# A change to a kernel

A Trainium2 kernel in raw Bass. Each change is traced through the code before it is run; then its result is given, and at the end why.

## The inputs

From the reference program:

~~~python
D_MODEL = 1024
BATCH = 1
SEQ = 256
DEPTH = 1
D_MIX = D_MODEL
D_CONV = D_MIX // 2
D_RET = D_MIX - D_CONV
N_RET_HEADS = 4
RET_HEAD_DIM = D_RET // N_RET_HEADS
CONV_WIDTH = 31
CHUNK = 128
D_FF = ((8 * D_MODEL // 3 + 255) // 256) * 256
D_PLE = 256
ROPE_BASE = 10000.0
EPS = 1e-6
D_IN = 2 * D_CONV + 4 * D_RET
DEPTH_2 = 2
GRID_W = 64
CTX_LEN = 256
N_MIXERS = 2
HEAD_DIM = 64
DA_HEADS = D_MODEL // (2 * HEAD_DIM)
NA_HEADS = D_MODEL // HEAD_DIM
NA_WIN_ROWS = 8
NA_WIN_COLS = 16
D_FF_2 = ((8 * D_MODEL + 3 * 256 - 1) // (3 * 256)) * 256
ROPE_THETA = 10000.0
Q_BLOCK = 128
_drawn_inputs = setup_inputs
def setup_inputs(seed=0):
    out = dict(first_inputs(seed))
    for name, value in second_inputs(seed + 1).items():
        if name != "x":
            out[name + "_2"] = value
    return out
def setup_inputs(seed=0):
    import zlib
    import numpy as np
    out = dict(_drawn_inputs(seed))
    spreads = {}
    factors = {'mix_pre_norm': 4.377,
     'conv_dw_b': 4.599,
     'conv_ln_w': 8.0,
     'conv_ln_b': 8.0,
     'mix_post_norm': 7.416,
     'ffn_pre_norm': 7.502,
     'ffn_post_norm': 8.0,
     'ple_post_norm': 8.0,
     'ada_b_2': 4.408,
     'norm_mix_2': 8.0,
     'norm_ffn_2': 5.067,
     'da_lambda_q1_2': 7.526,
     'da_lambda_k1_2': 8.0,
     'da_subln_2': 8.0,
     'na_rpb_2': 200.0,
     'norm_final_2': 23.274}
    for name, (base, spread) in spreads.items():
        noise = np.random.default_rng([zlib.crc32(name.encode()), seed]).standard_normal(out[name].shape)
        drawn = base * np.exp(spread * noise) if base else spread * noise
        out[name] = __import__('jax').numpy.asarray(drawn.astype(out[name].dtype))
    for name, factor in factors.items():
        out[name] = (out[name] * factor).astype(out[name].dtype)
    return out
~~~

## The kernel

This version passes the check below. Parts that the changes do not touch are left out, as marked.

~~~python
from contextlib import ExitStack
import numpy as np
import concourse.bass as bass
from concourse import mybir
F32 = mybir.dt.float32
F32R = mybir.dt.float32r
BF16 = mybir.dt.bfloat16
ALU = mybir.AluOpType
ACT = mybir.ActivationFunctionType
AX_X = mybir.AxisListType.X
P = 128
D = 1024
KT = D // P
SEQ = 256
NT = 2 * SEQ
FF = 2816
FT = FF // P
EPS = 1e-6
HALF = 4
SLOTS = 4
CONV_W = 31
# ... lines 22 to 24 left out
NA_H = 16
# ... lines 26 to 32 left out
        self.name, self.step0, self.steps, self.pair0 = name, step0, steps, pair0
        self.per_pair = 3 if name.startswith("dn") else 1
        self.body = 1 if name == "pp" else 2 * self.per_pair
        self.iters = steps // self.body
        self.pairs = 0 if name == "pp" else steps // self.per_pair
def plan():
    out, step, pair = {}, 0, 0
    for name, steps in PHASES:
# ... lines 41 to 44 left out
PH, STEPS = plan()
# ... lines 46 to 52 left out
CHUNKS, CHUNK = 4, 6
# ... lines 54 to 57 left out
    j, m, half = n // CHUNK, n % CHUNK // 2, n % 2
# ... lines 59 to 62 left out
XL_COUNT = {"m0": 6 * KT, "f0": 8 * KT, "m1": 10 * KT, "f1": 11 * KT}
# ... lines 64 to 75 left out
ADA_UNITS = 6 * D // P
ADA_SLOTS = 4
GU_LOOP = 7
ADA_WOVEN = {"out": (1, 2, 0, 2), "gu": (1, 2, 2, 2 * GU_LOOP), "gx": (3, 4, 2 + 2 * GU_LOOP, 3 * (PH["gu"].iters - GU_LOOP))}
# ... lines 80 to 85 stand in the diff
    ADA_WOVEN[_n] = (_per, _slots, _at, _per * PH[_n].pairs)
    _at += _per * PH[_n].pairs
ADA_EARLY = ADA_WOVEN["gu0"][2]
# ... lines 89 to 91 left out
def section(l, part):
    return KT * ([0, 1, 4, 2, 3, 5][part] if l == 0 else part)
def last_tenant(name, s):
    last = None
    for other, (_, slots, a0, units) in ADA_WOVEN.items():
        if other == name:
            return last
        if s < slots:
            last = max(a for a in range(a0, a0 + units) if (a - a0) % slots == s)
# ... lines 101 to 106 left out
def build(nc, wall, wada, cond, xin, pin, par, tab, tab_ret, tab_rope, tab_mask, rpb, out):
    with ExitStack() as ctx:
        sems = {}
        def S(name):
            if name not in sems:
                sems[name] = ctx.enter_context(nc.semaphore(name))
            return sems[name]
# ... lines 114 to 119 left out
        def at(name, shape, offset, dt=F32):
            size = 4 * int(np.prod(shape[1:]))
            assert offset + size <= base + arena_bytes, (name, offset + size - base - arena_bytes)
            return nc.alloc_sbuf_tensor_at(name, shape, dt, offset=offset)
        def sb(name, shape, dt=F32):
            o = cursor[0]
            cursor[0] = (o + 4 * int(np.prod(shape[1:])) + 31) // 32 * 32
            return at(name, shape, o, dt)
# ... lines 128 to 138 left out
        xh, xl = xhl[:, 0, :, :], xhl[:, 1, :, :]
# ... lines 140 to 142 left out
        wh = sb("wh", [P, SLOTS, HALF, 256], F32R)
        wl = sb("wl", [P, SLOTS, HALF, 256], F32R)
        rstd_at = cursor[0]
        rstd = sb("rstd", [P, SEQ])
        rcol = sb("rcol", [P, NT // P])
        ones = sb("ones", [P, P])
        ident = sb("ident", [P, P])
        mod = sb("mod", [P, 2, 48, 2])
        gsc = sb("gsc", [P, 2, 2, KT, 2])
# ... lines 152 to 157 stand in the diff
        prm_at = (big_at + BIG + 31) // 32 * 32
        prm = at("prm", [P, NPAR], prm_at)
        sq = at("sq", [P, KT, NT], xs_at)
# ... lines 161 to 166 stand in the diff
        r = Region(big_at, BIG)
        u = r.take("u", [P, 16, SEQ])
        vb = r.take("vb", [P, 2, 512])
# ... lines 170 to 210 left out
        bias = r.take("bias", [P, 2, NA_H, SEQ])
# ... lines 212 to 218 left out
        ps = ctx.enter_context(nc.psum_tensor("ps", [P, 8, 512], F32))
        landed = [S(f"landed{k}") for k in range(SLOTS)]
        hi_ready, lo_ready = S("hi_ready"), S("lo_ready")
        units_done = S("units_done")
        ada_landed = [S(f"ada_landed{k}") for k in range(ADA_SLOTS)]
        ada_used = S("ada_used")
        bank_free = S("bank_free")
# ... lines 226 to 239 left out
        sq_turned = at("sq_turned", [P, SEQ, KT], y_at)
        pre_acc = (y[:, 5, SEQ:NT], y[:, 6, SEQ:NT])
        def raw_tile(k):
# ... lines 243 to 248 stand in the diff
        def ada_slot(name, s):
            return ada_late[:, s, :] if name in ("gu0", "dn0") else ada[:, s, :]
        rstd_ps, sums_ps, acc_ps = ps[:, 4, :], ps[:, 7, 0:NT // P], ps[:, 7, SEQ:NT]
# ... lines 252 to 256 left out
        def run(eng, ph, body, peel=0):
            if ph.iters - peel > 1:
                with eng.Fori(0, ph.iters - peel) as i:
                    body(i)
            elif ph.iters - peel == 1:
                body(0)
            for i in range(ph.iters - peel, ph.iters):
                body(i)
        def pair_done(eng, ph, i, pair):
            late = 1 if ph.name == "out" and pair == 0 else 0
            eng.wait_ge(units_done, i * (2 * ph.body) + (2 * ph.step0 + 2 * ph.per_pair * (pair + 1) + late + SLOTS))
        def steps(eng, iters, per, depth, step):
# ... lines 269 to 284 left out
        class Link:
# ... lines 286 to 291 left out
            def steps(self, iters, per, depth, links, step):
# ... lines 293 to 345 left out
                def body(i, moved):
                    for s in range(n):
                        if name == "gu0" and isinstance(i, int):
                            for u_ in ((0, 1, 2, 3, 4, 5), ())[i] if s == 0 else ((), (6, 7))[i] if s == 2 else ():
                                load(u0 + u_, (u0 + u_) % SLOTS)
                        else:
                            load(i * n + (u0 + s), (u0 + s) % SLOTS, i * n + (u0 + s - back))
                        if name == "gu0" and isinstance(i, int):
                            turn = (((), (), (0, 1), (2, 3)), ((), (0, 1), (), (2, 3)))[i][s]
                        elif name == "gu0":
                            turn = ((), (0,), (1,), (2, 3))[s]
                        elif name == "gu" and isinstance(i, int):
                            for s_ in ((), (0,), (1,), (2,))[s]:
                                load_ada("gx", 0, 3 * (i - GU_LOOP) + s_)
                            continue
                        else:
                            turn = range(s * a // n, (s + 1) * a // n)
                        for s_ in turn:
                            load_ada(name, i, s_, moved)
# ... lines 365 to 452 left out
        def _(pool):
# ... lines 454 to 532 left out
            for i in range(KT // 2):
                for b in range(2):
# ... lines 535 to 541 left out
                    for c, src in parts:
                        ins = nc.gpsimd.tensor_tensor(qksl[:, b, c], src, qks[:, b, c].bitcast(F32), ALU.subtract)
# ... lines 544 to 546 left out
        def _(act):
            def high(u_, n, slot):
                act.wait_ge(landed[slot], n * 16)
                act.wait_ge(units_done, u_ + 1)
                nc.scalar.activation(wh[:, slot, :, :], raw[:, slot, :, :], ACT.Copy).then_inc(hi_ready, 1)
# ... lines 552 to 560 left out
            def second_step(ph):
                for half in range(2):
                    u_ = 2 * (ph.step0 + 1) + half
                    high(u_, u_ // SLOTS + 1, u_ % SLOTS)
            def stream_only(ph, peel=0):
                def body(i):
                    for j in range(ph.body):
                        high_step(ph, i, j)
                run(act, ph, body, peel)
            preloads = [0]
            def preload(func):
                if preloads[0]:
                    act.wait_ge(S("preloaded"), preloads[0])
                nc.scalar.activation(idle[:], eps[:], func).then_inc(S("preloaded"), 1)
                preloads[0] += 1
            def root(name, n, t0=0):
                act.wait_ge(S("sum_ready"), NORMS.index(name) + 1)
                nc.scalar.activation(rcol[:, t0 // P:n // P], sums(name)[:, t0 // P:n // P], ACT.Sqrt, scale=1.0 / D,
                                     bias=eps[:, 0:1]).then_inc(S("root_ready"), 1)
            def square_pair(ph, name, n, p, src=None):
# ... lines 581 to 587 left out
                elif n == NT and p == 3:
                    for o in range(2):
                        if o == 0:
                            act.wait_ge(S("tile_ready"), 1 + (name == "m1"))
                        else:
                            act.wait_ge(bank_free, ph.pair0 + p + 3)
                        nc.scalar.activation(new[:, o, :], src[:, 2 * p + o, 0:n], ACT.Square).then_inc(S("sq_new"), 1)
                    return
                else:
# ... lines 597 to 611 stand in the diff
                    if h_count is not None:
                        act.wait_ge(S("h_ready"), h_count + k + 1)
                    nc.scalar.activation(sq[:, k, t0:n], src[:, k, t0:n], ACT.Square).then_inc(S("sq_ready"), 1)
                    if between and k in between:
                        between[k]()
                root(name, n, t0)
            def split(sem, count0, src, n, scale=None, between=None):
                for k in range(KT):
                    if between and k in between:
                        between[k](k // 2)
# ... lines 622 to 634 stand in the diff
                    nc.scalar.activation(xh[:, k, c * SEQ:c * SEQ + SEQ], src(k) if callable(src) else src[:, k, :],
                                         ACT.Identity,
                                         bias=mod[:, l, section(l, 0) + k, c:c + 1]).then_inc(S("xh_ready"), 1)
# ... lines 638 to 640 left out
            def high_tiles(tiles):
                for k in tiles:
                    act.wait_ge(S("xr_ready"), k + 1)
                    nc.scalar.activation(xh[:, k, 0:SEQ], raw_tile(k), ACT.Copy).then_inc(S("xh_ready"), 1)
            def square_tiles(tiles):
                for k in tiles:
                    act.wait_ge(S(f"x_in{k // HALF}"), 16)
# ... lines 648 to 663 left out
            def condition_to(banks, parts=(0, 1)):
                for c in parts:
                    nc.scalar.activation(banks[c], csb[:, c, :].rearrange("p (a b) -> p a b", a=2), ACT.Copy)\
                        .then_inc(S("cond_psum"), 1)
# ... lines 668 to 696 left out
            for j in range(2):
# ... lines 698 to 709 left out
                for t in range(2):
                    ins = nc.scalar.activation(vb[:, t, 256 * j:256 * j + 256], ps[:, 2 * j, 256 * t:256 * t + 256], ACT.Copy,
                                               scale=rcol[:, t:t + 1])
# ... lines 713 to 732 left out
            for c in range(CONV_T):
                nc.scalar.activation(mix[:, c, :], cy[:, c, :], ACT.Silu, scale=par_ap("ln_w", c, 1),
                                     bias=par_ap("ln_b", c, 1)).then_inc(S("mix_conv"), 1)
# ... lines 736 to 744 left out
            nc.scalar.activation(pth[:], ptf[:], ACT.Copy).then_inc(S("p_hi"), 1)
# ... lines 746 to 755 left out
            def take_pp(pair):
                if pair < 3:
                    act.wait_ge(S("pp_ready"), pair + 1)
                else:
                    act.wait_ge(units_done, PP0 + 2 + SLOTS)
                nc.scalar.activation(ppo[:, 2 * pair:2 * pair + 2, :],
                                     ps[:, PP_BANKS[pair], :].rearrange("p (a b) -> p a b", a=2), ACT.Copy).then_inc(S("pp_taken"), 1)
            take_pp(0)
            norm("fpre1", h, SEQ, 0, between={5: lambda: take_pp(1)})
            split("xr_ready", KT, y, SEQ, None, {1: lambda k: take_pp(2)})
# ... lines 766 to 773 stand in the diff
                        pair_done(act, ph, i, j)
                        act.wait_ge(S("f_lo"), i * 2 + (f0 + j + 1))
                        if split:
# ... lines 777 to 783 stand in the diff
                        settled(act)
# ... lines 785 to 795 stand in the diff
            stream_summed(PH["dn"], "fpost1", SEQ)
            second_step(PH["pg"])
            split("h_ready", KT, h, SEQ)
# ... lines 799 to 819 left out
            for l in range(2):
# ... lines 821 to 839 left out
                if l == 0:
                    def exps(w):
# ... lines 842 to 845 left out
                        for m in range(2):
                            for t in range(1 if k3 < 2 else 2):
                                c = slice(0, 512) if k3 < 2 else slice(t * 256, t * 256 + 256)
                                nc.scalar.activation(e2[:, q, m, c], ps[:, b + m, c], ACT.Exp, scale=0.125,
                                                     bias=sm[:, r6, 2 * t + m:2 * t + m + 1],
# ... lines 851 to 871 left out
                    def out_high(b, t):
                        act.wait_ge(S("o_t"), 4 * b + t + 1)
                        nc.scalar.activation(xh[:, 4 * b:4 * b + 4, t * P:t * P + P],
                                             ps[:, 4 + t, :].rearrange("p (a b) -> p a b", a=4), ACT.Copy,
                                             scale=par_ap("subln")).then_inc(S("oh_ready"), 1)
# ... lines 877 to 904 left out
                else:
# ... lines 906 to 911 left out
                    def out_high(b):
                        for t in range(2):
                            act.wait_ge(S("no_t"), 2 * b + t + 1)
                            nc.scalar.activation(xh[:, 4 * b:4 * b + 4, t * P:t * P + P].rearrange("p a (r c) -> p a r c", c=64),
                                                 ps[:, t + 2 * b, :].rearrange("p (a r c) -> p a r c", a=4, c=64)[:, :, :, ::-1],
                                                 ACT.Copy).then_inc(S("oh_ready"), 1)
                    def step(i, w):
# ... lines 919 to 922 left out
                        if live(i, w, KT // 2, 4):
# ... lines 924 to 926 left out
                            for m in range(2):
                                nc.scalar.activation(e1[:, q, m, :], ps[:, 2 * q + m, :], ACT.Exp, bias=sm1[:, w, 2 + m:3 + m],
                                                     accum_out=sm1[:, w, 4 + m:5 + m]).then_inc(S("ne_ready"), 1)
# ... lines 930 to 938 stand in the diff
                            preload(ACT.Silu)
                        u_ = 2 * (PH["gu0"].step0 + 1) + half
                        high(u_, u_ // SLOTS + 1, u_ % SLOTS)
                gate_up(PH[f"gu{l}"], n, FT * (l + 1))
                stream_summed(PH[f"dn{l}"], ("m1", "final")[l], n, h)
        @block.tensor
        def _(pe):
            def unit_ready(ph, i, j, half):
                c = 2 * (ph.step0 + j) + half
                pe.wait_ge(lo_ready, i * (2 * ph.body) + (c + 1 + SLOTS))
                return c % SLOTS
            def banks_ready(ph, i, pair):
                pe.wait_ge(bank_free, i * 2 + (ph.pair0 + pair + 1))
            def three(o, wa, wb, xa, xb, start, stop):
                nc.tensor.matmul(o, wa, xa, start=start, stop=False, skip_group_check=True)
                nc.tensor.matmul(o, wa, xb, start=False, stop=False, skip_group_check=True)
                return nc.tensor.matmul(o, wb, xa, start=False, stop=stop, skip_group_check=True)
            def joined(o, wa, wb, k):
# ... lines 957 to 965 stand in the diff
                        for half in range(2):
                            slot = unit_ready(ph, i, j, half)
                            k0 = 2 * HALF * (j % ph.per_pair) + HALF * half
                            for o in range(2):
                                c = slice(o * P, o * P + P)
                                if within and isinstance(i, int) and (i, j) == (0, 0) and (half, o) in within:
# ... lines 972 to 978 stand in the diff
                                        mm = joined(ps[:, 2 * pair + o, :], wh[:, slot, kk, c], wl[:, slot, kk, c], k)
                                        continue
                                    mm = three(tile_bank(pair, o, n, wide), wh[:, slot, kk, c], wl[:, slot, kk, c],
                                               a[:, k, 0:n], b[:, k, 0:n], k == 0 and (n == NT or wide or o == 0), k == ktiles - 1)
# ... lines 983 to 988 stand in the diff
                def body(i):
                    for j in range(2):
                        if j:
                            within()
                        banks_ready(ph, i, j)
                        for half in range(2):
                            slot = unit_ready(ph, i, j, half)
                            for t in range(tiles):
                                o = ps[:, 2 * j + t // 2, (t % 2) * 256:(t % 2) * 256 + 256]
                                for kk in range(HALF):
                                    k = HALF * half + kk
                                    xa, xb = xh[:, k, t * P:t * P + P], xl[:, k, t * P:t * P + P]
                                    s0, s1_ = k == 0 and t % 2 == 0, k == KT - 1
                                    nc.tensor.matmul(o, xa, wh[:, slot, kk, :], start=s0, stop=False, skip_group_check=True)
                                    nc.tensor.matmul(o, xb, wh[:, slot, kk, :], start=False, stop=False, skip_group_check=True)
                                    mm = nc.tensor.matmul(o, xa, wl[:, slot, kk, :], start=False, stop=s1_,
                                                          skip_group_check=True)
                            mm.then_inc(units_done, 1)
                run(pe, ph, body)
            def wide_tokens(ph, within):
                for n in range(8):
                    u_, block, quarter = V1 + n, n // 4, n % 4
                    pe.wait_ge(lo_ready, u_ + 1 + SLOTS)
                    for t in range(4):
                        if n == 0 and t % 2 == 0:
                            pe.wait_ge(bank_free, ph.pair0 + 1 + t // 2)
# ... lines 1015 to 1034 left out
            def norm_sum(name, n, t0=0, waiting=(0, 0, 0), beside=None, behind=None):
# ... lines 1036 to 1248 left out
            for l in range(2):
# ... lines 1250 to 1361 left out
                else:
# ... lines 1363 to 1399 left out
                    def step(i, w):
                        first = isinstance(i, int) and i == 0
# ... lines 1402 to 1407 left out
                        if first and w == 2:
                            pe.wait_ge(bank_free, PH["wo1"].pair0 + 2)
# ... lines 1410 to 1414 left out
                    steps(pe, KT // 2, 4, 3, step)
                    pe.wait_ge(S("no_taken"), 2 + NA_H)
                    turn_out(1)
# ... lines 1418 to 1424 stand in the diff
        @block.vector
        def _(dve):
            link = Link(dve, "dve_link")
            V = nc.vector
# ... lines 1429 to 1435 stand in the diff
                if name in SPREAD:
                    dve.wait_ge(S("rstd_ready"), SPREAD.index(name) + 1)
            def lagged(first, then, lag):
# ... lines 1439 to 1443 left out
            def scale_in(src, n, gain):
                def scaled(k):
                    V.tensor_tensor(y[:, k, 0:n], src[:, k, 0:n], rstd_ps[:, 0:n], ALU.mult).then_inc(S("xr_ready"), 1)
                def low(k):
                    xh_count[0] += 1
                    dve.wait_ge(S("xh_ready"), xh_count[0])
# ... lines 1450 to 1467 stand in the diff
                t = slice(c * SEQ, c * SEQ + SEQ)
                tiles, lows = list(tiles), list(lows)
                for n_ in range(max(len(tiles), len(lows))):
                    for k in tiles[n_:n_ + 1]:
                        if callable(to) and k >= 4:
                            dve.wait_ge(S("xl_ready"), 4 * KT + k - 4 + 1)
                        V.scalar_tensor_tensor(to(k) if callable(to) else to[:, k, :], h[:, k, t], gsc[:, l, 0, k, c:c + 1], rstd_ps[:, t],
                                               ALU.mult, ALU.mult).then_inc(S("xr_ready"), 1)
                    for k in lows[n_:n_ + 1]:
# ... lines 1477 to 1479 left out
                        dve.wait_ge(S("xh_ready"), xh_count[0])
                        V.scalar_tensor_tensor(xl[:, k, t], to(k) if callable(to) else to[:, k, :], mod[:, l, section(l, 0) + k, c:c + 1],
                                               xh[:, k, t].bitcast(F32), ALU.add, ALU.subtract).then_inc(S("xl_ready"), 1)
            mod_flat = mod[:].rearrange("p l t c -> p (l t) c")
            def condition(name, i, j, rows=None):
                if name not in ADA_WOVEN:
                    return
                per, slots, a0, _ = ADA_WOVEN[name]
                late = name in ("gu0", "dn0")
                dve.wait_ge(S("cond_psum"), 4 if late else 2)
                both = csb_late if late else csb_ps
                for s in range(per * j, per * j + per) if rows is None else rows:
                    dve.wait_ge(ada_landed[s % slots],
                                i * (16 * 2 * per // slots) + 16 * (slot_tenants(name, s % slots) + s // slots + 1))
                    at_ = bass.ds(i * (2 * per) + (a0 + s), 1)
                    dve.wait_ge(ada_used, i * (2 * per) + (a0 + s + ADA_SLOTS))
                    junk = unread[:].rearrange("p (a b) -> p a b", a=2)
                    unit = ada_slot(name, s % slots).rearrange("p (a b) -> p a b", a=2)
                    V.scalar_tensor_tensor(junk, unit, 1.0, both[0], ALU.mult, ALU.mult,
                                           accum_out=mod_flat[:, at_, 0]).then_inc(S("ada_half"), 1)
                    dve.wait_ge(S("ada_half"), i * (2 * per) + (a0 + s + 1))
                    ins = V.scalar_tensor_tensor(junk, unit, 1.0, both[1], ALU.mult, ALU.mult,
                                                 accum_out=mod_flat[:, at_, 1])
                    ins.then_inc(ada_used, 1)
            def modulation(l, parts, gains):
                last_row = l * ADA_UNITS + max(section(l, part) for part in parts) + KT
                dve.wait_ge(ada_used, last_row + ADA_SLOTS)
                for part in parts:
                    rows = mod[:, l, section(l, part):section(l, part) + KT, :]
                    ins = V.tensor_tensor(rows, rows, par_ap("ada_b", l * ADA_UNITS + KT * part, KT).unsqueeze(2)
# ... lines 1510 to 1560 left out
            def take(ph, n, dst):
                def body(i):
                    for j in range(2):
                        pair_done(dve, ph, i, j)
                        V.tensor_scalar(dst[:, bass.ds(i * 4 + 2 * j, 2), 0:n], pair_banks(j, n), 1.0, None, ALU.mult)\
                            .then_inc(bank_free, 1)
                run(dve, ph, body)
            def take_summed(ph, dst, norm):
                for p in range(4):
# ... lines 1570 to 1575 left out
                    dve.wait_ge(S("sq_new"), 8 * list(SUMMED).index(norm) + 2 * p + 2)
                    V.tensor_scalar(dst[:, 2 * p:2 * p + 2, 0:SEQ], pair_banks(p % 2, SEQ), 1.0, None, ALU.mult)\
                        .then_inc(bank_free, 1)
                    if ph.name == "out" and p == 1:
                        dve.wait_ge(S("p_hi"), 1)
                        V.tensor_tensor(ptl[:], ptf[:], pth[:].bitcast(F32), ALU.subtract).then_inc(S("p_lo"), 1)
            def take_tokens(ph, tiles, dst):
                def body(i):
                    for j in range(2):
                        condition(ph.name, i, j)
                        pair_done(dve, ph, i, j)
                        V.tensor_scalar(dst[:, :, bass.ds(i * 512 + 256 * j, 256)],
                                        ps[:, 2 * j:2 * j + tiles // 2, :].rearrange("p a (b c) -> p (a b) c", b=2),
                                        1.0, None, ALU.mult).then_inc(bank_free, 1)
                run(dve, ph, body)
            def take_wide(block, dst):
                dve.wait_ge(units_done, V1 + 4 * (block + 1) + SLOTS)
# ... lines 1593 to 1603 stand in the diff
                        for c in range(n // SEQ):
                            t = slice(c * SEQ, c * SEQ + SEQ)
                            row = section(l, 2 + 3 * w) + k
                            ins = V.scalar_tensor_tensor(h[:, k, t], tile_bank(p % 2, o, n)[:, t], mod[:, l, row, c:c + 1],
                                                         h[:, k, t], ALU.mult, ALU.add)
# ... lines 1609 to 1624 stand in the diff
                        V.tensor_tensor(ft[:, j, 0:n], sil[:, j, 0:n], tile_bank(j, 1, n, ph.name in JOINED), ALU.mult)\
                            .then_inc(bank_free, 1)
                        dve.wait_ge(S("f_hi"), i * 2 + (f0 + j + 1))
                        f1 = bass.ds(i * 2 + j, 1)
# ... lines 1629 to 1635 stand in the diff
                if k >= HALF:
                    dve.wait_ge(S("xl_ready"), k - HALF + 1)
                V.tensor_scalar(raw_tile(k), h[:, k, 0:SEQ], par_ap("mix_pre", k, 1), None, ALU.mult).then_inc(S("xr_ready"), 1)
            def low_scaled(k):
                xh_count[0] += 1
                dve.wait_ge(S("xr_ready"), k + 1)
                dve.wait_ge(S("xh_ready"), xh_count[0])
                V.tensor_tensor(xl[:, k, 0:SEQ], raw_tile(k), xh[:, k, 0:SEQ].bitcast(F32), ALU.subtract)\
                    .then_inc(S("xl_ready"), 1)
            dve.wait_ge(S("gain_in"), 16)
            lagged(scaled_tile, low_scaled, 2)
            for half in range(2):
                dve.wait_ge(S("sq_ready"), HALF * half + HALF)
                V.tensor_reduce(pre_acc[half], sq_turned[:, :, HALF * half:HALF * half + HALF], AX_X, ALU.add).then_inc(S("pre_squares"), 1)
            dve.wait_ge(S("prm_in"), 16)
            dve.wait_ge(S("xl_ready"), KT)
# ... lines 1652 to 1657 left out
            V.tensor_reduce(lam4[:, 0:2], y[:, 0:2, 0:64], AX_X, ALU.add).then_inc(S("lam_dot"), 1)
# ... lines 1659 to 1778 left out
            for l in range(2):
# ... lines 1780 to 1873 left out
                else:
                    def take_query(p):
                        pair_done(dve, PH["q1"], 0, p)
                        src = pair_banks(p % 2, SEQ, True).rearrange("p a (r c) -> p a r c", c=64)[:, :, :, ::-1]
                        to = q1[:, 2 * p:2 * p + 2, :].rearrange("p a (r c) -> p a r c", c=64)
# ... lines 1879 to 1890 left out
                    def nmax(i, w):
# ... lines 1892 to 1894 left out
                        pair = ps[:, 2 * q:2 * q + 2, :]
# ... lines 1896 to 1898 left out
                    def ntake(i, w):
# ... lines 1900 to 1902 left out
                        V.tensor_tensor(o1[:, t, bass.ds(i * 256 + (w // 2) * P, P)].rearrange("p (m c) -> p m c", m=2),
                                        ps[:, 6 + q, 0:P].rearrange("p (m c) -> p m c", m=2),
                                        sm1[:, r4, 6:8].unsqueeze(2).to_broadcast([P, 2, 64]), ALU.mult).then_inc(S("no_taken"), 1)
                    def out_low(b):
                        for t in range(2):
                            dve.wait_ge(S("oh_ready"), 8 + 2 * b + t + 1)
                            x_ = (slice(None), slice(4 * b, 4 * b + 4), slice(t * P, t * P + P))
                            V.tensor_tensor(xl[x_].rearrange("p a (r c) -> p a r c", c=64),
                                            ps[:, t + 2 * b, :].rearrange("p (a r c) -> p a r c", a=4, c=64)[:, :, :, ::-1],
                                            xh[x_].bitcast(F32).rearrange("p a (r c) -> p a r c", c=64),
                                            ALU.subtract).then_inc(S("nol_ready"), 1)
# ... lines 1914 to 1921 left out
                    dve.wait_ge(S("masked"), 2)
                    for w in range(2):
                        nmax(0, w)
# ... lines 1925 to 1933 stand in the diff
                take_gated(PH[f"dn{l}"], n, l, 1, ("m1", "final")[l])
            recip("final", SEQ)
            for k in range(KT):
                V.scalar_tensor_tensor(y[:, k, 0:SEQ], h[:, k, 0:SEQ], par_ap("final", k, 1), rstd_ps[:, 0:SEQ], ALU.mult, ALU.mult)\
# ... lines 1938 to 1944 left out
def gate_up_tiles(g, u):
    both = np.stack([g.reshape(D, FT, P), u.reshape(D, FT, P)], axis=2)
# ... lines 1947 to 1969 left out
    half = np.concatenate([ar, ac, ar, ac])
# ... lines 1971 to 1998 left out
        gu = g["ffn_w_gate_up_2"][l]
# ... lines 2000 to 2028 left out
~~~

## The check

Each version is built for the chip and then run in the instruction-level simulator with its race detector on. The run must end, and the outputs must be finite and agree with the reference within bounds. A version can fail by a data race, a semaphore race, a deadlock, NaN or inf, wrong values, a read of memory that it has not written, or a refusal by the build. The simulator fills memory that was never written with NaN and refuses most reads of bytes that still belong to an earlier tile. The race detector takes semaphore waits and drains, with what follows from them, as order. Queue order serves between TensorE's matmuls and transposes, except in the row-tile case below; on another engine it does not order a compute instruction's write after an earlier compute instruction's read, whatever the distance. It also counts as data races, when nothing orders them, two engines on one PSUM bank and 32-partition quadrant, reads included; two matmuls from different row tiles of one tiling mode into one bank and quadrant; and two Pool instructions in which different Q7 cores both read or both write the same 16 partitions, the cores being counted from each operand's start partition. A wait on an engine's compute instruction covers its earlier compute instructions. Most reads of SBUF or PSUM bytes last written under another tensor's name are refused, padding included.

## Change 1, to the kernel above

~~~diff
--- before.py
+++ after.py
@@ -80,6 +80,7 @@
 OUT = (1, 3, 0, 2, 4, 5, 6, 7)
 GX_ROWS = ((0, 1), (2,))
 JOINED = ('gu1',)
+LED = ("gu1",)
 IN_U = (0, 1, 4, 5, 2, 3, 6, 7)
 _at = sum(ADA_WOVEN["gx"][2:])
 for _n, _per, _slots in (("dn", 3, 3), ("gu0", 2, 2), ("dn0", 3, 2)):
@@ -152,6 +153,7 @@
         lam4 = sb("lam4", [P, 8])
         eps = sb("eps", [P, 1])
         idle = sb("idle", [P, 1])
+        led = sb("led", [P, 2, 2])
         big_at = cursor[0]
         BIG = 4 * FT * NT * 2
         assert big_at + BIG <= base + arena_bytes, big_at + BIG - base - arena_bytes
@@ -161,6 +163,10 @@
         fh = {SEQ: at("fh1", [P, FT, SEQ], big_at, F32R), NT: at("fh2", [P, FT, NT], big_at, F32R)}
         fl = {SEQ: at("fl1", [P, FT, SEQ], big_at + 4 * FT * SEQ, F32R),
               NT: at("fl2", [P, FT, NT], big_at + 4 * FT * NT, F32R)}
+        xu = {SEQ: at("xu1", [P, 2, KT, 1, SEQ + 2], big_at + 8 * FT * SEQ, F32R),
+              NT: at("xu2", [P, 2, KT, 2, SEQ + 2], big_at + BIG - 8 * KT * (NT + 4), F32R)}
+        spread = {SEQ: at("spread1", [P, SEQ], big_at + 8 * FT * SEQ + 8 * KT * (SEQ + 2)),
+                  NT: at("spread2", [P, NT], big_at + BIG - 8 * KT * (NT + 4) - 4 * NT)}
         sf = at("sf", [P, 2, 2, NT], y_at)
         sil = at("sil", [P, 2, NT], y_at)
         ft = at("ft", [P, 2, NT], y_at + 8 * NT)
@@ -243,6 +249,12 @@
             return ps[:, (2, 3, 5, 6)[k % HALF], 0:SEQ]
         def post_tile(k):
             return ps[:, 5 + k % 4 // 2, k % 2 * SEQ:k % 2 * SEQ + SEQ]
+        def late_tile(k):
+            return ps[:, 5 + k % 3, 0:SEQ]
+        def led_banks(c):
+            return ps[:, 5 * c:5 * c + 2, :]
+        def led_before(l):
+            return (KT + 1) * sum(f"gu{m}" in LED for m in range(l))
         ln_sums, ln_ps = ps[:, 5, 0:2], ps[:, 2, 0:SEQ]
         csb_ps = (ps[:, 2:4, :], ps[:, 5:7, :])
         csb_late = (ps[:, 4:6, :], ps[:, 6:8, :])
@@ -597,15 +609,32 @@
                     act.wait_ge(bank_free, ph.pair0 + p + 3)
                     src = src[:, 2 * p:2 * p + 2, 0:n]
                 nc.scalar.activation(new, src, ACT.Square).then_inc(S("sq_new"), 2)
-            def stream_summed(ph, name, n, src=None):
+            def stream_summed(ph, name, n, src=None, ahead=None):
                 preload(ACT.Sqrt)
                 for j in range(ph.steps):
                     if j or ph.name.replace("dn", "gu") not in JOINED:
                         high_step(ph, 0, j)
                     if j and j % ph.per_pair == 0:
                         square_pair(ph, name, n, j // ph.per_pair - 1, src)
+                        if ahead:
+                            ahead(j // ph.per_pair - 1)
+                if ahead:
+                    for u_ in range(2 * (ph.step0 + ph.steps) + 2, 2 * (ph.step0 + ph.steps) + 4):
+                        high(u_, u_ // SLOTS + 1, u_ % SLOTS)
                 square_pair(ph, name, n, 3, src)
+                if ahead:
+                    ahead(3)
                 root(name, n)
+            def unscaled_high(l, n, p):
+                if p == 0:
+                    shift = mod[:, l, section(l, 3):section(l, 3) + KT, :]
+                    nc.scalar.activation(xu[n][:, 0, :, :, SEQ:SEQ + 2], shift.unsqueeze(2).to_broadcast([P, KT, n // SEQ, 2]),
+                                         ACT.Copy).then_inc(S("xu_high"), 1)
+                for k in (2 * p, 2 * p + 1):
+                    for c in range(n // SEQ):
+                        ins = nc.scalar.activation(xu[n][:, 0, k, c, 0:SEQ], h[:, k, c * SEQ:c * SEQ + SEQ], ACT.Copy,
+                                                   scale=gsc[:, l, 1, k, c:c + 1])
+                    ins.then_inc(S("xu_high"), 1)
             def norm(name, src, n, h_count=None, t0=0, between=None):
                 preload(ACT.Sqrt)
                 for k in range(KT):
@@ -622,13 +651,15 @@
                     act.wait_ge(S(sem), count0 + k + 1)
                     nc.scalar.activation(xh[:, k, 0:n], src[:, k, 0:n], ACT.Copy,
                                          scale=1.0 if scale is None else scale[:, k:k + 1]).then_inc(S("xh_ready"), 1)
-            def split_shifted(count0, l, shift, n):
+            def split_shifted(count0, l, shift, n, src=None, between=None):
                 for k in range(KT):
                     act.wait_ge(S("xr_ready"), count0 + k + 1)
                     for c in range(n // SEQ):
                         t = slice(c * SEQ, c * SEQ + SEQ)
-                        nc.scalar.activation(xh[:, k, t], y[:, k, t], ACT.Identity,
+                        nc.scalar.activation(xh[:, k, t], src(k) if src else y[:, k, t], ACT.Identity,
                                              bias=mod[:, l, section(l, shift) + k, c:c + 1]).then_inc(S("xh_ready"), 1)
+                    if between and k in between:
+                        between[k]()
             def split_part(count0, l, c, tiles, src):
                 for k in tiles:
                     act.wait_ge(S("xr_ready"), count0 + k + 1)
@@ -766,8 +797,26 @@
             second_step(PH["gu"])
             take_pp(3)
             def gate_up(ph, n, f0):
-                def body(i, ahead=0):
-                    for j in range(2):
+                def first_led():
+                    pair_done(act, ph, 0, 0)
+                    for c in range(n // SEQ):
+                        nc.scalar.activation(led[:, c, :], led_banks(c)[:, :, SEQ + c], ACT.Copy).then_inc(S("led_bias"), 1)
+                    u_ = 2 * (ph.step0 + 2)
+                    for u_ in range(u_ + (ph.name in JOINED), u_ + 2):
+                        high(u_, u_ // SLOTS + 1, u_ % SLOTS)
+                    preload(ACT.Silu)
+                    act.wait_ge(S("f_lo"), f0 + 1)
+                    for c in range(n // SEQ):
+                        act.wait_ge(S(f"led_{ph.name}"), c + 1)
+                        ins = nc.scalar.activation(sil[:, 0, c * SEQ:c * SEQ + SEQ], led_banks(c)[:, 0, 0:SEQ], ACT.Silu,
+                                                   bias=led[:, c, 0:1])
+                    ins.then_inc(S("silu_ready"), 1)
+                    act.wait_ge(bank_free, ph.pair0 + 3)
+                    nc.scalar.activation(fh[n][:, 0, :], ft[:, 0, 0:n], ACT.Copy).then_inc(S("f_hi"), 1)
+                    if ph.name == "gu0":
+                        condition_to(csb_late)
+                def body(i, ahead=0, first=0):
+                    for j in range(first, 2):
                         split = ph.name in JOINED
                         if j >= ahead and not split:
                             high_step(ph, i, j)
@@ -777,7 +826,7 @@
                             nc.scalar.activation(sf[:, :, j, SEQ:NT], ps[:, 2 * j:2 * j + 2, SEQ:NT], ACT.Copy)\
                                 .then_inc(S(f"small_{ph.name}"), 1)
                             high_half(ph, i, j + 1, 0)
-                            act.wait_ge(S(f"joined_{ph.name}"), i * 2 + (j + 1))
+                            act.wait_ge(S(f"joined_{ph.name}"), i * 2 + (j + 1 - (ph.name in LED)))
                         nc.scalar.activation(sil[:, j, 0:n], tile_bank(j, 0, n, split), ACT.Silu)\
                             .then_inc(S("silu_ready"), 1)
                         act.wait_ge(bank_free, i * 2 + (ph.pair0 + j + 3))
@@ -785,11 +834,15 @@
                         nc.scalar.activation(fh[n][:, i * 2 + j, :], ft[:, j, 0:n], ACT.Copy).then_inc(S("f_hi"), 1)
                         if split:
                             high_half(ph, i, j + 1, 1)
-                if ph.name == "gu1":
-                    second_step(ph)
-                if ph.name != "gu0":
-                    preload(ACT.Silu)
-                body(0, 1)
+                if ph.name in LED:
+                    first_led()
+                    body(0, 2, 1)
+                else:
+                    if ph.name == "gu1":
+                        second_step(ph)
+                    if ph.name != "gu0":
+                        preload(ACT.Silu)
+                    body(0, 1)
                 with act.Fori(1, ph.iters) as i:
                     body(i)
             gate_up(PH["gu"], SEQ, 0)
@@ -930,9 +983,19 @@
                     steps(act, KT // 2, 4, 2, step)
                     out_high(1)
                 n = NT if l == 0 else SEQ
-                stream_summed(PH[f"wo{l}"], f"f{l}", n, h)
-                split_shifted((4 + 3 * l) * KT, l, 3, n)
-                if l == 0:
+                led_ahead = f"gu{l}" in LED
+                def keep_spread():
+                    nc.scalar.activation(spread[n][:], rstd_ps[:, 0:n], ACT.Copy).then_inc(S("spread_kept"), 1)
+                stream_summed(PH[f"wo{l}"], f"f{l}", n, h, (lambda p: unscaled_high(l, n, p)) if led_ahead else None)
+                if led_ahead:
+                    u_ = 2 * (PH["gu1"].step0 + 2)
+                    between = {5: keep_spread}
+                    if l:
+                        between[3] = lambda: high(u_, u_ // SLOTS + 1, u_ % SLOTS)
+                    split_shifted((4 + 3 * l) * KT, l, 3, n, late_tile if l else None, between)
+                else:
+                    split_shifted((4 + 3 * l) * KT, l, 3, n)
+                if l == 0 and not led_ahead:
                     for half in range(2):
                         condition_to(csb_late, (half,))
                         if half:
@@ -957,9 +1020,25 @@
                 nc.tensor.matmul(o, wa, xhl[:, :, k, 0:SEQ], start=k == 0, stop=False, skip_group_check=True)
                 return nc.tensor.matmul(o[:, SEQ:2 * SEQ], wb, xh[:, k, 0:SEQ], start=False, stop=k == KT - 1,
                                         skip_group_check=True)
+            def led_groups(ph, l, n, first, last):
+                for g in range(first, last):
+                    half, o, kk = g // 8, g // 4 % 2, g % 4
+                    if g == 0:
+                        banks_ready(ph, 0, 0)
+                    if g % 8 == 0:
+                        unit_ready(ph, 0, 0, half)
+                    k, slot, cols = HALF * half + kk, (2 * ph.step0 + half) % SLOTS, slice(o * P, o * P + P)
+                    if o == 0:
+                        pe.wait_ge(S("xu_ready"), led_before(l) + k + 2)
+                    for c in range(n // SEQ):
+                        mm = three(led_banks(c)[:, o, 0:SEQ + 2], wh[:, slot, kk, cols], wl[:, slot, kk, cols],
+                                   xu[n][:, 0, k, c, :], xu[n][:, 1, k, c, :], k == 0, k == KT - 1)
+                    if g % 8 == 7:
+                        mm.then_inc(units_done, 1)
             def features(ph, n, a=xh, b=xl, ktiles=KT, fresh=None, wide=False, within=None, first=0):
-                def body(i):
-                    for j in range(ph.body):
+                led = ph.name in LED
+                def body(i, j0=0):
+                    for j in range(j0, ph.body):
                         pair = j // ph.per_pair
                         if j % ph.per_pair == 0:
                             banks_ready(ph, i, pair)
@@ -972,7 +1051,7 @@
                                     within[half, o]()
                                 for kk in range(min(HALF, ktiles - k0)):
                                     k = k0 + kk
-                                    if fresh and o == 0 and pair == 0:
+                                    if fresh and o == 0 and pair == led and (not led or isinstance(i, int)):
                                         sem, n0, each = fresh
                                         pe.wait_ge(S(sem), n0 + each * (k + 1))
                                     if ph.name in JOINED:
@@ -983,6 +1062,10 @@
                             mm.then_inc(units_done, 1)
                 if first:
                     body(1)
+                elif led:
+                    body(0, 1)
+                    with pe.Fori(1, ph.iters) as i:
+                        body(i)
                 else:
                     run(pe, ph, body, ph.iters - 1 if within else 0)
             def tokens(ph, tiles, within):
@@ -1418,7 +1501,12 @@
                     pe.wait_ge(S("nol_ready"), 2)
                     within = {(1, 0): lambda: pe.wait_ge(S("nol_ready"), 4)}
                 features(PH[f"wo{l}"], n, within=within)
-                norm_sum(f"f{l}", n, waiting=(10, 3, 13) if l else (6, 3, 26))
+                if f"gu{l}" in LED:
+                    ends = (0, 5, 7, 16) if l else (0, 4, 5, 16)
+                    norm_sum(f"f{l}", n, waiting=[lambda a=a, b=b: led_groups(PH[f"gu{l}"], l, n, a, b)
+                                                  for a, b in zip(ends, ends[1:])])
+                else:
+                    norm_sum(f"f{l}", n, waiting=(10, 3, 13) if l else (6, 3, 26))
                 features(PH[f"gu{l}"], n, fresh=("xl_ready", XL_COUNT[f"f{l}"] - n // SEQ * KT, n // SEQ))
                 features(PH[f"dn{l}"], n, fh[n], fl[n], FT, fresh=("f_lo", 2 + FT * (l + 1), 1))
             norm_sum("final", SEQ, waiting=(10, 3, 0))
@@ -1429,7 +1517,7 @@
             for name, n in (("ada_used", ADA_SLOTS), ("bank_free", 2), ("f_lo", 2), ("osq_done", 2), ("npt_ready", 2), ("no_taken", 2)):
                 dve.sem_inc(S(name), n)
             V.memset(up[:, :, 0:CONV_W - 1], 0.0)
-            xh_count = [0]
+            xh_count, xu_count = [0], [0]
             def recip(name, n, t0=0):
                 dve.wait_ge(S("root_ready"), NORMS.index(name) + 1)
                 V.reciprocal(rcol[:, t0 // P:n // P], rcol[:, t0 // P:n // P]).then_inc(S("rcol_ready"), 1)
@@ -1450,18 +1538,36 @@
                     V.scalar_tensor_tensor(xl[:, k, 0:n], y[:, k, 0:n], gain[:, k:k + 1], xh[:, k, 0:n].bitcast(F32),
                                            ALU.mult, ALU.subtract).then_inc(S("xl_ready"), 1)
                 lagged(scaled, low, 4)
-            def modulate(l, w, n):
+            def unscaled_low(l, n, p):
+                def wait():
+                    xu_count[0] += 1
+                    dve.wait_ge(S("xu_high"), xu_count[0])
+                if p == 0:
+                    wait()
+                    shift = mod[:, l, section(l, 3):section(l, 3) + KT, :]
+                    V.tensor_tensor(xu[n][:, 1, :, :, SEQ:SEQ + 2], shift.unsqueeze(2).to_broadcast([P, KT, n // SEQ, 2]),
+                                    xu[n][:, 0, :, :, SEQ:SEQ + 2].bitcast(F32), ALU.subtract).then_inc(S("xu_ready"), 1)
+                for k in (2 * p, 2 * p + 1):
+                    wait()
+                    for c in range(n // SEQ):
+                        ins = V.scalar_tensor_tensor(xu[n][:, 1, k, c, 0:SEQ], h[:, k, c * SEQ:c * SEQ + SEQ],
+                                                     gsc[:, l, 1, k, c:c + 1], xu[n][:, 0, k, c, 0:SEQ].bitcast(F32),
+                                                     ALU.mult, ALU.subtract)
+                    ins.then_inc(S("xu_ready"), 1)
+            def modulate(l, w, n, to=None):
                 parts = [slice(c * SEQ, c * SEQ + SEQ) for c in range(n // SEQ)]
                 def scaled(k):
+                    if to and k >= 3:
+                        dve.wait_ge(S("xl_ready"), XL_COUNT[f"f{l}"] - KT + k - 3 + 1)
                     for c, t in enumerate(parts):
-                        ins = V.scalar_tensor_tensor(y[:, k, t], h[:, k, t], gsc[:, l, w, k, c:c + 1], rstd_ps[:, t],
+                        ins = V.scalar_tensor_tensor(to(k) if to else y[:, k, t], h[:, k, t], gsc[:, l, w, k, c:c + 1], rstd_ps[:, t],
                                                      ALU.mult, ALU.mult)
                     ins.then_inc(S("xr_ready"), 1)
                 def low(k):
                     for c, t in enumerate(parts):
                         xh_count[0] += 1
                         dve.wait_ge(S("xh_ready"), xh_count[0])
-                        V.scalar_tensor_tensor(xl[:, k, t], y[:, k, t], mod[:, l, section(l, 3 * w) + k, c:c + 1],
+                        V.scalar_tensor_tensor(xl[:, k, t], to(k) if to else y[:, k, t], mod[:, l, section(l, 3 * w) + k, c:c + 1],
                                                xh[:, k, t].bitcast(F32), ALU.add, ALU.subtract).then_inc(S("xl_ready"), 1)
                 lagged(scaled, low, 2)
             def modulate_part(l, c, tiles, lows, to):
@@ -1593,11 +1699,13 @@
                 for t in range(0, 4, 2):
                     V.tensor_scalar(dst[:, t:t + 2, 512 * block:512 * block + 512], ps[:, 4 * block + t:4 * block + t + 2, :],
                                     1.0, None, ALU.mult).then_inc(bank_free, 1)
-            def take_gated(ph, n, l, w, norm):
+            def take_gated(ph, n, l, w, norm, ahead=False):
                 for p in range(4):
                     condition(ph.name, p // 2, p % 2)
                     if p:
                         add_squares(norm, n, p - 1)
+                        if ahead:
+                            unscaled_low(l, n, p - 1)
                     pair_done(dve, ph, 0, p)
                     for o in range(2):
                         k = 2 * p + o
@@ -1609,16 +1717,37 @@
                         if n == NT and p == 3 and o == 0:
                             ins.then_inc(S("tile_ready"), 1)
                     ins.then_inc(bank_free, 1)
+                if ahead:
+                    unscaled_low(l, n, 3)
             def gate_up(ph, n, f0):
-                def body(i):
-                    for j in range(2):
+                def first_led():
+                    dve.wait_ge(S("f_lo"), f0 + 1)
+                    dve.wait_ge(S("spread_kept"), 2 if n == SEQ and "gu0" in LED else 1)
+                    for c in range(n // SEQ):
+                        dve.wait_ge(S("led_bias"), (2 if n == SEQ and "gu0" in LED else 0) + c + 1)
+                        both = led_banks(c)[:, :, 0:SEQ]
+                        V.tensor_tensor(both, both, spread[n][:, c * SEQ:c * SEQ + SEQ].unsqueeze(1).to_broadcast([P, 2, SEQ]),
+                                        ALU.mult).then_inc(S(f"led_{ph.name}"), 1)
+                    dve.wait_ge(S("silu_ready"), f0 + 1)
+                    for c in range(n // SEQ):
+                        t = slice(c * SEQ, c * SEQ + SEQ)
+                        dve.wait_ge(S(f"led_{ph.name}"), c + 1)
+                        ins = V.scalar_tensor_tensor(ft[:, 0, t], led_banks(c)[:, 1, 0:SEQ], led[:, c, 1:2], sil[:, 0, t],
+                                                     ALU.add, ALU.mult)
+                    ins.then_inc(bank_free, 1)
+                    dve.wait_ge(S("f_hi"), f0 + 1)
+                    V.tensor_tensor(fl[n][:, 0, :], ft[:, 0, 0:n], fh[n][:, 0, :].bitcast(F32), ALU.subtract)\
+                        .then_inc(S("f_lo"), 1)
+                    condition(ph.name, 0, 0)
+                def body(i, j0=0):
+                    for j in range(j0, 2):
                         if ph.name == "gu" and isinstance(i, int):
                             condition("gx", 0, 0, [3 * (i - GU_LOOP) + s for s in GX_ROWS[j]])
                         else:
                             condition(ph.name, i, j)
                         dve.wait_ge(S("f_lo"), i * 2 + (f0 + j + 1))
                         if ph.name in JOINED:
-                            dve.wait_ge(S(f"small_{ph.name}"), i * 2 + (j + 1))
+                            dve.wait_ge(S(f"small_{ph.name}"), i * 2 + (j + 1 - (ph.name in LED)))
                             V.tensor_tensor(pair_banks(j, n, True), pair_banks(j, n, True), sf[:, :, j, SEQ:NT], ALU.add)\
                                 .then_inc(S(f"joined_{ph.name}"), 1)
                         dve.wait_ge(S("silu_ready"), i * 2 + (f0 + j + 1))
@@ -1629,7 +1758,13 @@
                         V.tensor_tensor(fl[n][:, f1, :].rearrange("p a b -> p (a b)"), ft[:, j, 0:n],
                                         fh[n][:, f1, :].rearrange("p a b -> p (a b)").bitcast(F32),
                                         ALU.subtract).then_inc(S("f_lo"), 1)
-                run(dve, ph, body, ph.iters - GU_LOOP if ph.name == "gu" else 0)
+                if ph.name in LED:
+                    first_led()
+                    body(0, 1)
+                    with dve.Fori(1, ph.iters) as i:
+                        body(i)
+                else:
+                    run(dve, ph, body, ph.iters - GU_LOOP if ph.name == "gu" else 0)
             def scaled_tile(k):
                 if k % HALF == 0:
                     dve.wait_ge(S(f"x_in{k // HALF}"), 16)
@@ -1925,9 +2060,9 @@
                     take_wide(1, v1)
                     link.steps(KT // 2, 4, 4, 12, step)
                     out_low(1)
-                take_gated(PH[f"wo{l}"], n, l, 0, f"f{l}")
+                take_gated(PH[f"wo{l}"], n, l, 0, f"f{l}", f"gu{l}" in LED)
                 recip(f"f{l}", n)
-                modulate(l, 1, n)
+                modulate(l, 1, n, late_tile if l and "gu1" in LED else None)
                 gate_up(PH[f"gu{l}"], n, FT * (l + 1))
                 if l == 0:
                     modulation(0, (5,), 2)
~~~

### Trace

1. Hunks in order.
- `LED = ("gu1",)`: one phase on the new path, so l = 1, n = 256.
- `led`: 16 bytes in SBUF.
- `xu1`, `xu2`, `spread1`, `spread2`: overlays in the big region.
- `late_tile` (banks 5, 6, 7), `led_banks` (banks 0, 1 for c = 0), `led_before`.
- ACT `stream_summed(..., ahead)`, `unscaled_high`: `xu_high`, two units of gu1 step 1 split early.
- ACT `split_shifted`: source from PSUM, callbacks `between`.
- ACT `first_led`, `body(i, ahead, first)`: `led_bias`, `led_gu1`, `silu_ready`, `f_hi`.
- ACT tail: `keep_spread` reads `rstd_ps`, increments `spread_kept`.
- PE `led_groups`, `features` with `j0`, `norm_sum` with callables in `waiting`.
- DVE `unscaled_low`, `modulate(to)`, `take_gated(ahead)`, `first_led`, shifted `small_` count.

2. Space of the overlays. `xu1` starts at 8*22*256 = 45056 and holds 2*8*258*4 = 16512 bytes, up to 61568; `spread1` ends at 62592. BIG is 4*22*512*2 = 90112. `fh1` ends at 22528 and `fl1` at 45056, so neither overlaps `xu1`. `xu2` is never written with this LED. The total after 16 more bytes, rounded up to 32, cannot be formed from the printed lines; growth is small.

3. Are `xu` bytes written before PE reads them? ACT writes the two shift columns at p = 0 and two tiles per p: 1 + 8 increments of `xu_high`. DVE waits 1, 2, ..., 9 in the same order and makes 9 increments of `xu_ready`. `led_before(1)` is 9 * 0 = 0, since gu0 is not in LED. PE waits k + 2: 2 for k = 0, 5 for k = 3, 9 for k = 7. All 258 columns of tile k are there. The shift view [P, 8, 1, 2] matches `xu[:, 0, :, :, 256:258]`. ACT's read of h follows the `bank_free` wait in `square_pair`, which covers DVE's write of that pair.

4. Does the algebra hold? Banks 0 and 1 hold W·(h·gsc) in columns 0:256 and W·shift in 256 and 257. `led` takes column SEQ + 0 of both banks. DVE multiplies by `spread`, ACT adds `led[:, 0, 0:1]` inside Silu, DVE adds `led[:, 0, 1:2]` and multiplies. That equals the former value. The DVE multiply has one PSUM input, and spread is in SBUF, so the operands are legal.

5. Could the streams block each other? ACT at j = 1 runs `ahead(0)`; DVE's `unscaled_low(0)` stands before `pair_done` of p = 1. PE wo1 step 3 needs the bank release of p = 1, already reachable. The two extra `high` calls need wo1 step 3's units, which need no later ACT work. DVE's `unscaled_low(3)` needs ACT's `ahead(3)`, placed before `root`. `led_groups` for g = 7 to 15 needs `xu_ready` 9, also independent of `root`. The `between[3]` unit needs units_done from g = 7, whose inputs are already reachable. How `norm_sum` places or calls the callables lies in left-out lines, so its form is not decided here. No cycle shows.

6. Unit order of the weights: wo1's last `high_step` gives gu1 step 0, the early pair gives step 1, `between[3]` gives step 2 half 0, `first_led` gives `range(u_ + 1, u_ + 2)`, step 2 half 1. Nothing is skipped or doubled. PE makes one `units_done` at g = 7 and one at g = 15, then `body(0, 1)` begins at step 1. `small_gu1` and `joined_gu1` begin at j = 1 with value 1, so the lowered counts agree.

7. Late tiles. Does DVE overwrite bank 5 + k%3 while ACT reads it? Tile 3 reuses bank 5; `scaled(3)` waits `xl_ready` 88 - 8 + 1 = 81, the completion of `low(0)`, which itself waited for ACT's `xh_ready`. Tile 7 (bank 6) waits 85, `low(4)`. Neighbouring tiles have other banks. Issue with lag 2 is scaled 0, 1, 2, low 0, scaled 3, so that wait can be met. These banks are closed by the `xl_ready` line.

8. Next, the new reader of bank 4. `rstd_ps` is `ps[:, 4, :]`. ACT runs `keep_spread` through `between = {5: keep_spread}`, after its activation for k = 5:
`nc.scalar.activation(spread[n][:], rstd_ps[:, 0:n], ACT.Copy)`.
Before it ACT has waited only `act.wait_ge(S("xr_ready"), count0 + k + 1)`, with count0 = 56 and k = 5: 62, the completion of `scaled(5)`. DVE still has `scaled(6)` and `scaled(7)` to run, and both read `rstd_ps[:, t]` in bank 4, all partitions.

9. Does anything put `scaled(6)` and `scaled(7)` before the copy? They raise `xr_ready` to 63 and 64; ACT waits for 63 only at k = 6, after `keep_spread`. Does anything put them after it? `scaled(7)` waits `xl_ready` 85, so `low(4)`, so ACT's `xh_ready` for k = 4, ahead of the copy. Even if the left-out body of `lagged` puts `low(5)` in front of `scaled(7)`, it waits for the k = 5 activation, whose increment precedes `keep_spread`. `spread_kept` is awaited only in DVE's `first_led`. So neither direction is ordered.

10. Is read beside read harmless? The Trainium skill's PSUM page says any two different engines on one bank and quadrant collide, ScalarE read with VectorE read included, and the columns touched do not matter. The check counts the same pair as a data race.

11. Remaining places. In `first_led`, DVE's multiply on banks 0 and 1 waits `led_bias`; ACT's Silu waits `led_gu1`; DVE's second read waits `silu_ready`. PE works in banks 2 and 3 on step 1. `spread` is read after `spread_kept` 1. These are ordered.

12. Weighing: the counts, algebra and slots hold together. The fault met is bank 4, where ACT's `keep_spread` at k = 5 stands unordered beside DVE's `scaled(6)` and `scaled(7)`. It needs no unusual schedule for an order-based detector. The unseen `norm_sum` carries lesser doubt. The forecast is a data race by PSUM bank conflict.

Verdict before the run: it fails with a data race (chance of passing: 14 in 100).

### Result

The version failed with a data race.

~~~text
PsumBankConflict: PSUM bank conflict (core 0): DVE READ(ps) and the earlier PE WRITE(ps) both use PSUM bank 1, partitions 0-31, and nothing orders them: the earlier instruction is PE instruction #7148 and engine DVE is only synchronized with PE instructions through #7131.
Prior Instruction I-8312 :  PE Matmult out=[dt.float32@ps_set+512:[[4096, 128], [1, 258]]] in=[dt.float32r@xu1_71_set:[[4128, 128], [1, 258]], dt.float32r@wl_54_set+2176:[[4096, 128], [1, 128]]] start_tensor_calc=False stop_tensor_calc=False tile_size=(128, 128) tile_position=(0, 0) 
Current Instruction I-10901 : DVE TensorScalarPtr wait:S[units_done]>=246 out=[dt.float32@h_49_set+3072:[[4096, 128], [1, 256]]] in=[dt.float32@ps_set+512:[[4096, 128], [1, 256]], dt.float32@mod_59_set+140:[[192, 128], [1, 1]], dt.float32@h_49_set+3072:[[4096, 128], [1, 256]]] op0=AluOpType.mult reverse0=False op1=AluOpType.add reverse1=False apply_transpose=False is_tensor_scalar_addr=False is_scalar_tensor_tensor=True is_tensor_tensor_scan=False negate_second_output=False 
~~~

## Trying a fix

DVE's instruction writes `h_49_set+3072`: with rows of 512 that is k = 6, so p = 3, o = 0 of `take_gated` for wo1. It reads `ps_set+512`, bank 1, through `tile_bank(1, 0, n)`. The PE instruction with `[1, 258]` columns is `led_groups` at o = 1, bank 1.
`banks_ready(ph, 0, 0)` asks `bank_free` for `ph.pair0 + 1`. The semaphore starts at 2, so this proves the release of every wo1 pair but the last, which sits in bank 1. Formerly gu1 began only after the whole of `norm_sum` and its own `xl_ready` waits, which kept it behind that read; the new `led_groups` calls run inside `norm_sum`, without the `xl_ready` waits.
The o = 1 group needs `ph.pair0 + 2`. Placing that wait at g = 4 leaves the bank 0 groups early.
Steps 8 and 9 also found unordered bank 4 reads in the same change: `keep_spread` must follow k = 7, whose `xr_ready` wait covers `scaled(7)`.

~~~diff
--- before.py
+++ after.py
@@ -990,5 +990,5 @@
                 if led_ahead:
                     u_ = 2 * (PH["gu1"].step0 + 2)
-                    between = {5: keep_spread}
+                    between = {7: keep_spread}
                     if l:
                         between[3] = lambda: high(u_, u_ // SLOTS + 1, u_ % SLOTS)
@@ -1026,4 +1026,6 @@
                     if g == 0:
                         banks_ready(ph, 0, 0)
+                    if g == 4 and n == SEQ:
+                        banks_ready(ph, 0, 1)
                     if g % 8 == 0:
                         unit_ready(ph, 0, 0, half)
~~~

The g = 4 wait covers DVE's last wo1 read before PE starts bank 1. That release needs only finished wo1 units and ACT's work for p = 2, none of it behind `led_groups`, so no cycle appears. At k = 7 ACT has waited for `scaled(7)`, DVE's last read of bank 4 there, and `spread_kept` is awaited only in `first_led`. No count or space changes. Left-out lines of `norm_sum` and the order of `mod` against ACT's earlier reads are the remaining risk. Chance of passing: 79 in 100.

The patched version passed the check.

The pass confirms that both edits together satisfy the check, though not on a chip. The g = 4 wait cures the reported fault: bank 1 is written only after DVE has taken wo1's last pair. It gives up the overlap of g = 4 with that take. No run tested the `keep_spread` hunk alone, so its need rests on the code. No further place shows.

## Why change 1 failed

Two engines that use one PSUM bank and quadrant, be it to write or to read, need an order between them, as the rule under The check demands. The waits for `xu` give none here: for k = 0 to 3 PE waits for `xu_ready` 2 to 5, which DVE raises in `unscaled_low` for p = 0 and p = 1, before it takes pair 3. A chip is exposed too: the Trainium skill's PSUM page makes a TensorE write beside a VectorE read a collision, and `start` at k = 0 can overwrite the pair 3 sums.

The trace in hindsight. The outcome was reached by a wrong cause: the trace blamed bank 4, while the message names bank 1, PE against DVE.

Step 12 goes wrong in "The fault met is bank 4". Step 4 named banks 0 and 1, and step 5 followed `led_groups` only for blocking, so the trace never asked who still held bank 1. Step 11 looked at banks 0 and 1 again, but only inside `first_led`, after the unordered write.

The missing order of steps 8 and 9 stands in the code, but the first run stopped at bank 1 and did not report it. Step 5 left the form of `norm_sum` undecided; the message shows that a group at o = 1 reached bank 1 with nothing to order DVE's read against it.

To carry over. When matmuls of the next phase are moved ahead of a wait, recount what the remaining bank wait proves, and map the last pair of the earlier phase to its real bank, since narrow and wide tiles may place the same pair index in different banks.
